# A change to a kernel

A Trainium2 kernel in Tile. Each change is traced through the code before it is run; then its result is given, and at the end why.

## The inputs

From the reference program:

~~~python
D_MODEL = 1024
BATCH = 1
SEQ = 512
DEPTH = 2
CHUNK = 64
Q_BLOCK = 128
N_A = DEPTH // 2
N_B = DEPTH - N_A
ALPHA = (2.0 * DEPTH) ** 0.25
BETA = (8.0 * DEPTH) ** -0.25
A_HEAD_DIM = 64
A_HEADS = D_MODEL // A_HEAD_DIM
LORA_W = 64
LORA_A = 64
LORA_G = 128
GN_EPS = 64e-5
B_HEAD_DIM = 64
B_HEADS = D_MODEL // (2 * B_HEAD_DIM)
SUBLN_EPS = 1e-5
REL_BUCKETS = 32
REL_MAX_DIST = 128
D_FF = 4 * D_MODEL
LN_EPS = 1e-5
kernel_name = "rwkv7_diffattn_yoco_deepnorm"
_drawn_inputs = setup_inputs
def setup_inputs(seed: int = 0) -> dict:
    key = jax.random.key(seed)
    ks = iter(jax.random.split(key, 40))
    d = D_MODEL
    f32 = jnp.float32
    def nrm(shape, s):
        return jax.random.normal(next(ks), shape, f32) * s
    x = jax.random.normal(next(ks), (BATCH, SEQ, d), f32)
    a_mu = jax.random.uniform(next(ks), (N_A, 6, d), f32)
    a_w_r = nrm((N_A, d, d), d ** -0.5)
    a_w_k = nrm((N_A, d, d), d ** -0.5)
    a_w_v = nrm((N_A, d, d), BETA * d ** -0.5)
    a_w_o = nrm((N_A, d, d), BETA * d ** -0.5)
    a_w0 = jax.random.uniform(next(ks), (N_A, d), f32, -6.0, 1.0)
    a_w1 = nrm((N_A, d, LORA_W), d ** -0.5)
    a_w2 = nrm((N_A, LORA_W, d), 0.5 * LORA_W ** -0.5)
    a_a0 = nrm((N_A, d), 0.1)
    a_a1 = nrm((N_A, d, LORA_A), d ** -0.5)
    a_a2 = nrm((N_A, LORA_A, d), 0.5 * LORA_A ** -0.5)
    a_g1 = nrm((N_A, d, LORA_G), d ** -0.5)
    a_g2 = nrm((N_A, LORA_G, d), LORA_G ** -0.5)
    a_k_k = 0.85 + nrm((N_A, d), 0.05)
    a_k_a = 1.0 + nrm((N_A, d), 0.05)
    a_r_k = nrm((N_A, A_HEADS, A_HEAD_DIM), 0.1)
    a_lnx_g = 1.0 + nrm((N_A, d), 0.05)
    a_lnx_b = nrm((N_A, d), 0.01)
    b_w_kv = jnp.concatenate([nrm((d, d), d ** -0.5), nrm((d, d), BETA * d ** -0.5)], axis=1)
    b_w_q = nrm((N_B, d, d), d ** -0.5)
    b_lam = nrm((N_B, 4, B_HEAD_DIM), 0.1)
    b_subln_g = 1.0 + nrm((N_B, 2 * B_HEAD_DIM), 0.05)
    b_w_o = nrm((N_B, d, d), BETA * d ** -0.5)
    rel_bias = nrm((REL_BUCKETS, B_HEADS), 0.5)
    mlp_w1 = nrm((DEPTH, d, D_FF), BETA * d ** -0.5)
    mlp_w2 = nrm((DEPTH, D_FF, d), BETA * D_FF ** -0.5)
    ln_g = 1.0 + nrm((DEPTH, 2, d), 0.05)
    ln_b = nrm((DEPTH, 2, d), 0.01)
    return {"x": x, "a_mu": a_mu, "a_w_r": a_w_r, "a_w_k": a_w_k, "a_w_v": a_w_v,
            "a_w_o": a_w_o, "a_w0": a_w0, "a_w1": a_w1, "a_w2": a_w2, "a_a0": a_a0,
            "a_a1": a_a1, "a_a2": a_a2, "a_g1": a_g1, "a_g2": a_g2, "a_k_k": a_k_k,
            "a_k_a": a_k_a, "a_r_k": a_r_k, "a_lnx_g": a_lnx_g, "a_lnx_b": a_lnx_b,
            "b_w_kv": b_w_kv, "b_w_q": b_w_q, "b_lam": b_lam, "b_subln_g": b_subln_g,
            "b_w_o": b_w_o, "rel_bias": rel_bias, "mlp_w1": mlp_w1, "mlp_w2": mlp_w2,
            "ln_g": ln_g, "ln_b": ln_b}
def setup_inputs(seed=0):
    import zlib
    import numpy as np
    out = dict(_drawn_inputs(seed))
    spreads = {}
    factors = {'a_w1': 8.0,
     'a_w2': 8.0,
     'a_a0': 6.934,
     'a_k_k': 20.461,
     'a_k_a': 5.46,
     'a_lnx_g': 5.964,
     'a_lnx_b': 34.443,
     'b_lam': 8.0,
     'b_subln_g': 4.683}
    for name, (base, spread) in spreads.items():
        noise = np.random.default_rng([zlib.crc32(name.encode()), seed]).standard_normal(out[name].shape)
        drawn = base * np.exp(spread * noise) if base else spread * noise
        out[name] = __import__('jax').numpy.asarray(drawn.astype(out[name].dtype))
    for name, factor in factors.items():
        out[name] = (out[name] * factor).astype(out[name].dtype)
    return out
~~~

## The kernel

This version passes the check below. Parts that the changes do not touch are left out, as marked.

~~~python
import math
from contextlib import ExitStack
import concourse.bass as bass
import concourse.tile as tile
from concourse import mybir
from concourse._compat import with_exitstack
F32 = mybir.dt.float32
F32R = mybir.dt.float32r
I32 = mybir.dt.int32
AF = mybir.ActivationFunctionType
ALU = mybir.AluOpType
AX = mybir.AxisListType
PSUM = bass.MemoryType.PSUM
DRAM = bass.MemoryType.DRAM
P = 128
D = 1024
T = 512
NT = T // P
NK = D // P
CH = 64
NCH = T // CH
HD = 64
NPAIR = 8
WCOL = 256
ALPHA = 4.0 ** 0.25
CDEC = math.exp(-0.5)
GN_EPS = 64e-5
LN_EPS = 1e-5
SUBLN_EPS = 1e-5
LAMBDA_INIT = 0.8 - 0.6 * math.exp(-0.3)
SCALE = HD ** -0.5
NEG = -1.0e30
C_ID = 0
C_MASK = 128
C_SEL = 256
C_B2 = 384
C_SM = 386
C_J = 898
NCST = 898 + 128
V_MU, V_W0, V_A0, V_KK, V_KA, V_RK, V_LG, V_LB = 0, 6, 7, 8, 9, 10, 11, 12
V_NG, V_NB = 13, 17
NVEC = 21
NAR = 1
NAFF = 1
IPOOL, FDVE, BDVE = "2", "3", ""
QB = (3, 2, 1, 0)
PLAN = "k0 r0 k1 F0 B0 F1 A0 B1 k2 A1 i0 k3 r1 m r2 r3 F2 B2 F3 v0 j0 A2 B3 s00 s01 A3 i1 v1 s02 F4 v2 s03 j1 B4 F5 v3 s04 s05 x A4 B5 s06 s07 A5 i2 F6 s10 B6 F7 A6 s11 B7 A7 i3 s12 s13 f00 f01 j2 s20 s14 f10 s21 s15 s22 s16 s23 s17 f11 j3 w0 s24 s30 f20 s25 s31 s26 s32 s27 s33 s34 f21 f30 w1 s35 s36 s37 f31"
HS, HI, HA, HF = 200, 3000, 300, 0
class Trunk:
    def __init__(self, ctx, tc, a):
        self.ctx, self.tc, self.nc, self.a = ctx, tc, tc.nc, a
        self.n = 0
        self.w4, self.nd = None, 0
    def pool(self, name, bufs=1, side=None, space=None, ctx=None):
        kw = {}
        if side is not None:
            kw["side"] = side
        if space is not None:
            kw["space"] = space
        if space is None:
            kw["reuse_waits"] = "tile"
        return (ctx or self.ctx).enter_context(self.tc.tile_pool(name=name, bufs=bufs, **kw))
    def t(self, pool, tag, shape, dt=F32, bufs=None):
        self.n += 1
        kw = {} if bufs is None else {"bufs": bufs}
        return pool.tile(list(shape), dt, tag=tag, name=f"{tag}_{self.n}", **kw)
    def mul(self, eng, out, in0, in1):
        return eng.tensor_tensor(out=out, in0=in0, in1=in1, op=ALU.mult)
    def rsqrt(self, pool, tag, v, shape, bufs=4, rows=P):
        nc = self.nc
        y = self.t(pool, tag, shape, bufs=bufs)[0:rows]
        w = self.t(pool, tag, shape, bufs=bufs)[0:rows]
        nc.vector.tensor_scalar(out=y.bitcast(I32), in0=v.bitcast(I32), scalar1=-0.5,
                                scalar2=1597463007.0, op0=ALU.mult, op1=ALU.add)
        for _ in range(3):
            nc.vector.tensor_tensor(out=w, in0=y, in1=y, op=ALU.mult)
            nc.vector.scalar_tensor_tensor(out=w, in0=w, scalar=-0.5, in1=v, op0=ALU.mult, op1=ALU.mult)
            nc.vector.scalar_tensor_tensor(out=y, in0=w, scalar=1.5, in1=y, op0=ALU.add, op1=ALU.mult)
        return y
    def split(self, hi, lo, src, lo_eng=None):
        self.nc.scalar.copy(out=hi, in_=src)
        (lo_eng or self.nc.vector).tensor_tensor(out=lo, in0=src, in1=hi, op=ALU.subtract)
    def unit(self, src, lo_eng=None):
        wp = self.wp
        if self.w4 is not None:
            self.nw += 1
            wp = self.w4 if self.nw % 8 >= 4 else wp
        hi = self.t(wp, "whi", [P, D], F32R)
        lo = self.t(wp, "wlo", [P, D], F32R)
        s = self.t(self.ws, "wst", [P, D])
        self.nc.sync.dma_start(out=s, in_=src)
        self.split(hi, lo, s, lo_eng)
        return hi, lo
    def weight(self, src, lo_eng=None):
        w = []
        for i in range(2):
            u = [z.rearrange("p (k c) -> p k c", c=WCOL) for z in self.unit(src[:, i * D:(i + 1) * D], lo_eng)]
            w += [(u[0][:, k], u[1][:, k]) for k in range(4)]
        return w
    def fourth(self, ph):
        self.w4, self.nw = self.pool("w4", 4, ctx=ph), -1
        ph.callback(lambda: setattr(self, "w4", None))
    def dense(self):
        self.nd += 1
        return self.t(self.psA, "as"[self.nd % 2], [P, T])
    def mm3(self, ps, lhs, rhs, first, last):
        (lh, ll), (rh, rl) = lhs, rhs
        mm = self.nc.tensor.matmul
        mm(ps, lh, rh, start=first, stop=False)
        mm(ps, lh, rl, start=False, stop=False)
        mm(ps, ll, rh, start=False, stop=last)
    def dbg(self, name, ap):
        d = self.a.get("dbg", {})
        if name in d:
            self.nc.sync.dma_start(out=d[name], in_=ap)
    def setup(self):
        nc, a = self.nc, self.a
        cp = self.pool("const")
        self.cp = cp
        self.cst = self.t(cp, "cst", [P, NCST])
        self.cv = self.t(cp, "cv", [P, NVEC, NK])
        nc.sync.dma_start(out=self.cv, in_=a["cvec"])
        nc.sync.dma_start(out=self.cst, in_=a["cst"])
        self.ident = self.cst[:, C_ID:C_ID + P]
        self.dr = self.pool("dr", space=DRAM)
    def wunit(self, src, kh, lo_eng=None):
        h = NK // 2
        hi = self.t(self.wp, "whi", [P, h, WCOL], F32R)
        lo = self.t(self.wp, "wlo", [P, h, WCOL], F32R)
        for i in range(0, h, 2):
            s = self.t(self.ws, "wst", [P, 2, WCOL])
            k0 = kh * h + i
            self.nc.sync.dma_start(out=s.rearrange("p k c -> p (k c)"), in_=src[:, k0 * WCOL:(k0 + 2) * WCOL])
            self.split(hi[:, i:i + 2], lo[:, i:i + 2], s, lo_eng)
        return hi, lo
    def rwkv(self):
        nc, a, tc = self.nc, self.a, self.tc
        V, S, G, PE = nc.vector, nc.scalar, nc.gpsimd, nc.tensor
        cst, cv = self.cst, self.cv
        self.kD = self.t(self.dr, "kD", [NPAIR, P, T])
        self.rD = self.t(self.dr, "rD", [NPAIR, P, T])
        self.vD = self.t(self.dr, "vD", [T, D])
        self.rnD = self.t(self.dr, "rnD", [16, T])
        self.ssD = self.t(self.dr, "ssD", [4, 4, T])
        nbD = self.t(self.dr, "nbD", [4, 16, 4, 32, 32])
        gbD = self.t(self.dr, "gbD", [4, 16, 4, 32, 32])
        self.yD = self.t(self.dr, "yD", [NPAIR, P, T])
        accD = self.t(self.dr, "accD", [NT, P, D])
        with ExitStack() as ph:
            psA = self.pool("psA", 2, space=PSUM, ctx=ph)
            psE = self.pool("psE", 2, space=PSUM, ctx=ph)
            psB = self.pool("psB", 2, space=PSUM, ctx=ph)
            lp = self.pool("lora", 1, ctx=ph)
            ip = self.pool("inv", 1, ctx=ph)
            ep = self.pool("ew", 1, ctx=ph)
            ar_ = self.pool("arena", 4, ctx=ph)
            wx = ph.enter_context(ExitStack())
            self.ws = self.pool("ws1", 3, ctx=wx)
            self.wp = self.pool("wp1", 2, ctx=wx)
            xc = ph.enter_context(ExitStack())
            xp = self.pool("xp", 1, side="right", ctx=xc)
            cvh = self.t(lp, "cvh", [P, 2, NK])
            S.activation(out=cvh, in_=cv[:, V_W0:V_A0 + 1, :], func=AF.Copy, scale=0.5)
            oka = self.t(lp, "oka", [P, NK])
            V.tensor_scalar(out=oka, in0=cv[:, V_KA, :], scalar1=-0.5, scalar2=1.0, op0=ALU.mult, op1=ALU.add)
            hka = self.t(lp, "hka", [P, NK])
            V.tensor_scalar_mul(hka, cv[:, V_KA, :], 0.5)
            nkk = self.t(lp, "nkk", [P, NK])
            V.tensor_scalar_mul(nkk, cv[:, V_KK, :], -1.0)
            self.rkb = self.t(lp, "rkb", [P, NK, 2])
            V.tensor_tensor(out=self.rkb, in0=cv[:, V_RK, :].unsqueeze(2).to_broadcast([P, NK, 2]),
                            in1=cst[:, C_B2:C_B2 + 2].unsqueeze(1).to_broadcast([P, NK, 2]), op=ALU.mult)
            self.half = self.t(lp, "half", [P, 2])
            V.memset(self.half[:, 0:1], 0.5)
            V.memset(self.half[:, 1:2], -0.5)
            self.hg = self.t(lp, "hg", [P, T])
            self.hwa = self.t(lp, "hwa", [P, T])
            self.cc = (cvh, hka, oka, nkk)
            cvm = self.t(lp, "cvm", [P, 6, NK])
            V.tensor_scalar(out=cvm, in0=cv[:, V_MU:V_MU + 6, :], scalar1=-1.0, scalar2=1.0, op0=ALU.mult, op1=ALU.add)
            def big(tag, shape, dt=F32):
                return self.t(ar_, tag, shape, dt)
            l1 = big("ba", [P, NK, 256])
            lts = [big("ba", [P, 4, T]) for _ in range(2)]
            lts = [t[:, j] for t in lts for j in range(4)]
            xt = self.t(xp, "xt", [P, NK, T + 1])
            V.memset(xt[:, :, 0:1], 0.0)
            for c in range(4):
                nc.sync.dma_start(out=xt[:, 2 * c:2 * c + 2, 1:T + 1], in_=a["xT"][:, 2 * c:2 * c + 2, :])
                nc.sync.dma_start(out=l1[:, 2 * c:2 * c + 2, :], in_=a["l1"][:, 2 * c:2 * c + 2, :])
            pw = self.t(psB, "ch", [P, T])
            pa = self.t(psB, "ch", [P, T])
            pg = self.t(psB, "yy", [P, T])
            n = 0
            for c in range(NK):
                x0 = xt[:, c, 1:T + 1]
                xx = lts[c % 2]
                G.tensor_tensor(out=xx, in0=xt[:, c, 0:T], in1=x0, op=ALU.subtract)
                for i, ps, c0, r in ((1, pw, 0, slice(0, 64)), (4, pa, 64, slice(64, P)), (5, pg, 128, slice(0, P))):
                    mx = lts[2 + n % 6]
                    n += 1
                    V.scalar_tensor_tensor(out=mx, in0=xx, scalar=cv[:, V_MU + i, c:c + 1], in1=x0,
                                           op0=ALU.mult, op1=ALU.add)
                    PE.matmul(ps[r, :], l1[:, c, c0:c0 + r.stop - r.start], mx, start=(c == 0), stop=(c == NK - 1))
            S.activation(out=self.hwa[0:64], in_=pw[0:64, :], func=AF.Tanh)
            S.activation(out=self.hg, in_=pg, func=AF.Sigmoid)
            S.copy(out=self.hwa[64:P], in_=pa[64:P, :])
            def mix(i, tag):
                his = [big(tag, [P, 4, T], F32R) for _ in range(2)]
                los = [big(tag, [P, 4, T], F32R) for _ in range(2)]
                his = [his[c // 4][:, c % 4, :] for c in range(NK)]
                los = [los[c // 4][:, c % 4, :] for c in range(NK)]
                for c in range(NK):
                    tmp = self.t(xp, "tmp", [P, T], bufs=3)
                    S.activation(out=tmp, in_=xt[:, c, 1:T + 1], func=AF.Copy, scale=cvm[:, i, c:c + 1])
                    V.scalar_tensor_tensor(out=tmp, in0=xt[:, c, 0:T], scalar=cv[:, V_MU + i, c:c + 1], in1=tmp,
                                           op0=ALU.mult, op1=ALU.add)
                    self.split(his[c], los[c], tmp)
                return his, los
            def proj_T(m, src):
                ps = [self.t(psA, "a", [P, T]) for _ in range(2)]
                for kh in range(2):
                    w = self.wunit(src, kh, G)
                    for h in range(2):
                        for k in range(4):
                            kk = 4 * kh + k
                            self.mm3(ps[h], tuple(z[:, k, h * P:(h + 1) * P] for z in w), (m[0][kk], m[1][kk]),
                                     kk == 0, kk == NK - 1)
                return ps
            mk = mix(2, "bb")
            mr = mix(0, "bc")
            def k_proj(g):
                ps = proj_T(mk, a["wk"][g])
                sqs = []
                for q in range(2):
                    p = 2 * g + q
                    ev = self.t(self.ws, "ev", [P, T], bufs=2)
                    V.tensor_copy(out=ev, in_=ps[q])
                    nc.sync.dma_start(out=self.kD[p], in_=ev)
                    sq = self.t(ep, "rnb", [P, T], bufs=2)
                    S.activation(out=sq, in_=ps[q], func=AF.Square, scale=cv[:, V_KK, p:p + 1])
                    sqs.append(sq)
                pss = self.t(psE, "e", [P, T])
                for q in range(2):
                    PE.matmul(pss[0:4, :], cst[:, C_SEL + 16 * q:C_SEL + 16 * q + 4], sqs[q], start=(q == 0), stop=(q == 1))
                ss = self.t(ep, "rnb", [P, T], bufs=2)
                V.tensor_scalar_max(ss[0:4], pss[0:4, :], 1e-24)
                s8 = self.t(lp, "s8", [P, CH], bufs=2)[0:32]
                nc.sync.dma_start(out=self.ssD[g], in_=ss[0:4])
                nc.sync.dma_start(out=s8, in_=self.ssD[g].rearrange("h (c t) -> (h c) t", t=CH))
                rn = self.rsqrt(lp, "rn", s8, [P, CH], 2, 32)
                nc.sync.dma_start(out=self.rnD[4 * g:4 * g + 4].rearrange("h (c t) -> (h c) t", t=CH), in_=rn)
            def r_proj(g):
                for h, ps in enumerate(proj_T(mr, a["wr"][g])):
                    ev = self.t(self.ws, "ev", [P, T], bufs=2)
                    S.copy(out=ev, in_=ps)
                    nc.sync.dma_start(out=self.rD[2 * g + h], in_=ev)
            def v_proj(g):
# ... lines 259 to 266 left out
                for i in range(2):
                    vr = self.t(self.ws, "ev", [P, 2, WCOL], bufs=2)
                    S.copy(out=vr, in_=ps[i])
                    nc.sync.dma_start(out=self.vD[2 * i * P:(2 * i + 2) * P, g * WCOL:(g + 1) * WCOL].rearrange("(b p) c -> p b c", p=P),
                                      in_=vr)
            grp, el, cm2 = {}, {}, None
            def start(g):
                tag = ("ba", "bc", "bb", "ba")[g]
                grp[g] = {"ab": big(tag, [P, 2, NCH, P]), "ra": [big(tag, [P, 2, NCH, P]) for _ in range(2)],
                          "nat": big(tag, [P, 2, NCH, P]), "pc": self.t(lp, "gpc", [P, 2, NCH], bufs=3),
                          "bon": self.t(lp, "bon", [P, NCH, 2], bufs=4)}
            def F(p):
                with tc.high_priority(offset=HA):
                    el[p] = self.front(ep, lp, pse, p)
            def B(p):
                with tc.high_priority(offset=HA):
                    el[p] = self.back(ep, lp, pse, p, el[p])
            def A(p):
                g, q = p // 2, p % 2
                if q == 0:
                    start(g)
                gd = grp[g]
                with tc.high_priority(offset=HA):
                    self.amat(pse, p, gd, el[p])
                    for half in range(2):
                        r0 = 64 * q + 32 * half
                        nc.sync.dma_start(out=nbD[g, :, 2 * q + half].rearrange("u s t -> s u t"),
                                          in_=gd["ab"].rearrange("p h c t -> p (h c) t")[r0:r0 + 32, :, 32 * half:32 * half + 32])
            def inv(g):
                with tc.high_priority(offset=HI):
                    self.inverse(ip, nbD[g], gbD[g], G if str(g) in IPOOL else V)
            def inv2(g):
                with tc.high_priority(offset=HI):
                    self.inverse2(cm, ((psB, "ch"), (psB, "yy"), (psA, "a"), (psA, "a"))[g], gbD[g], grp[g])
            pse = (psE, "e")
            acc = []
            def wo(g):
                if not acc:
                    for i in range(2):
                        acc.append(big("bc", [P, 2, D]))
                        nc.sync.dma_start(out=acc[i], in_=a["x"][256 * i:256 * i + 256, :].rearrange("(b p) c -> p b c", p=P))
                yhl = big("bc", [P, 2, 2, T], F32R)
                for q in range(2):
                    yt = self.t(ep, "k32", [P, T], bufs=2)
                    nc.sync.dma_start(out=yt, in_=self.yD[2 * g + q])
                    self.split(yhl[:, q, 0], yhl[:, q, 1], yt, G)
                for n in range(2):
                    ws = []
                    for q in range(2):
                        s = self.t(ep, "k32", [P, T], bufs=2)
                        nc.sync.dma_start(out=s, in_=a["wo"][2 * g + q, :, n * T:(n + 1) * T])
                        hi = self.t(ep, ("r32", "av")[n], [P, T], F32R, bufs=2)
                        lo = self.t(ep, ("rnb", "t1")[n], [P, T], F32R, bufs=2)
                        self.split(hi, lo, s, G)
                        ws.append((hi, lo))
                    for tt in range(NT):
                        ps = self.t(psA, "a", [P, T])
                        for q in range(2):
                            self.mm3(ps, tuple(yhl[:, q, i, tt * P:(tt + 1) * P] for i in range(2)), ws[q], q == 0, q == 1)
                        o = acc[tt // 2][:, tt % 2, n * T:(n + 1) * T]
                        V.scalar_tensor_tensor(out=o, in0=o, scalar=(ALPHA if g == 0 else 1.0), in1=ps, op0=ALU.mult, op1=ALU.add)
                        if g == 1:
                            nc.sync.dma_start(out=accD[tt, :, n * T:(n + 1) * T], in_=o)
            for step in PLAN.split():
                op, arg = step[0], step[1:]
                if op == "m":
                    mv = mix(3, "bb")
                    xc.close()
                    cm = self.pool("cm", 1, side="right", ctx=ph)
# ... lines 336 to 340 left out
                elif op == "s":
                    g, c = int(arg[0]), int(arg[1])
                    if c == 0:
                        grp[g]["yr"] = self.t(cm2, "yr", [P, NCH, 2, HD], bufs=2 if g else 1)
                    with tc.high_priority(offset=HS):
                        self.chunk(psB, cm, c, g, grp[g])
                elif op == "f":
                    with tc.high_priority(offset=HF):
                        self.finish(cm2, psE, int(arg[0]), grp[int(arg[0])], int(arg[1]))
                else:
                    {"k": k_proj, "r": r_proj, "v": v_proj, "F": F, "B": B, "A": A, "i": inv, "j": inv2, "w": wo}[op](int(arg))
        rp = self.pool("res", 1)
# ... lines 353 to 360 left out
        with ExitStack() as ph:
# ... lines 362 to 365 left out
            for p in range(4, 8):
                yt = self.t(yp, "yt", [P, NT, P], bufs=2)
                nc.sync.dma_start(out=yt.rearrange("p a b -> p (a b)"), in_=self.yD[p])
                hi = self.t(yp, "yh", [P, NT, P], F32R, bufs=4)
                lo = self.t(yp, "yl", [P, NT, P], F32R, bufs=4)
                self.split(hi, lo, yt)
                ys.append((hi, lo))
            for i in range(NT):
                nc.sync.dma_start(out=self.acc[i], in_=accD[i])
            for t2 in range(2):
# ... lines 376 to 382 left out
                for tt in range(2):
                    for n in range(2):
                        o = self.acc[2 * t2 + tt][:, n * T:(n + 1) * T]
                        nc.vector.tensor_tensor(out=o, in0=o, in1=pss[tt][n], op=ALU.add)
                    self.ln(0, gb, 2 * t2 + tt, False)
    def amat(self, pse, p, gd, d):
        q = p % 2
        nc, cst = self.nc, self.cst
        V, S, PE = nc.vector, nc.scalar, nc.tensor
        ru, rv = slice(64 * q, 64 * q + 64), slice(64 - 64 * q, 128 - 64 * q)
        ra, nat = gd["ra"][q], gd["nat"][:, q]
        mask = cst[:, C_MASK:C_MASK + P].unsqueeze(1).to_broadcast([P, 4, P])
        for h in range(2):
            hs = slice(64 * h, 64 * h + 64)
# ... lines 397 to 404 left out
                    PE.matmul(ps[:, c, :], d["bk"][hs, 4 * b + c].rearrange("p a t -> p (a t)"),
                              d["ar"][hs, 4 * b + c].rearrange("p a t -> p (a t)"), start=True, stop=True)
                V.tensor_tensor(out=gd["ab"][ru, h, cs, :], in0=ps[ru], in1=mask[ru], op=ALU.mult)
                V.tensor_tensor(out=ra[rv, h, cs, :], in0=ps[rv], in1=mask[rv], op=ALU.mult)
        for b in range(2):
            ps = self.t(*pse, [P, 4, P])
            for c in range(4):
                PE.transpose(ps[:, c, :], d["bk"][:, 4 * b + c].rearrange("p a t -> p (a t)"), self.ident)
            S.copy(out=nat[:, 4 * b:4 * b + 4], in_=ps)
        pb = self.t(*pse, [P, NCH, 2])
        for c in range(NCH):
            PE.matmul(pb[ru, c, :], d["rk"][:, c * CH:(c + 1) * CH], self.rkb[:, p], start=True, stop=True)
        S.copy(out=gd["bon"][ru], in_=pb[ru])
    def vload(self, cm, c, g):
        r = []
        for q in range(2):
            rv = slice(64 - 64 * q, 128 - 64 * q)
            t = self.t(cm, "uv", [P, 2, HD], bufs=8)
            self.nc.sync.dma_start(out=t[rv].rearrange("p h d -> p (h d)"),
                                   in_=self.vD[c * CH:(c + 1) * CH, (2 * g + q) * P:(2 * g + q + 1) * P])
            if c == 0:
                self.nc.vector.memset(t[64 * q:64 * q + 64], 0.0)
            r.append(t)
        return r
    def inverse(self, ip, nbD, gbD, E):
        nc = self.nc
        V, S, G, PE = nc.vector, nc.scalar, nc.gpsimd, nc.tensor
        NU = self.t(ip, "nu", [P, 32, 32], bufs=2)
        GU = self.t(ip, "gu", [P, 16, 32], bufs=2)
        nc.sync.dma_start(out=GU, in_=self.a["i32"])
        nb = nbD.rearrange("u b s t -> (u b) (s t)")
        nc.sync.dma_start(out=NU.rearrange("p s t -> p (s t)"),
                          in_=bass.AP(tensor=nb.tensor, offset=nb.offset, ap=[[0, 2], [1024, 64], [1, 1024]]))
        for s in range(31):
            n, m = 31 - s, s // 2 + 1
            tm = self.t(ip, "gtm", [P, 144], bufs=3)
            tmv = tm[:, 0:m * n].rearrange("p (i t) -> p i t", t=n)
            gv = GU[:, 0:m, s + 1:32]
            E.tensor_tensor(out=tmv, in0=GU[:, 0:m, s:s + 1].to_broadcast([P, m, n]),
                            in1=NU[:, s:s + 1, s + 1:32].to_broadcast([P, m, n]), op=ALU.mult)
            E.tensor_tensor(out=gv, in0=gv, in1=tmv, op=ALU.add)
        for r in range(2):
            nc.sync.dma_start(out=gbD.rearrange("u b (j r) t -> r (u b) j t", r=2)[r], in_=GU[64 * r:64 * r + 64])
    def inverse2(self, ip, pse, gbD, gd):
        nc = self.nc
        V, S, G, PE = nc.vector, nc.scalar, nc.gpsimd, nc.tensor
        gt = self.t(ip, "gt", [P, 16, 32])
        gf = self.t(ip, "gf", [P, 16, CH], bufs=2)
        gd["gf"] = gf
        half = [(slice(64 * q + 32 * f, 64 * q + 32 * f + 32), q, f) for q in range(2) for f in range(2)]
        nc.sync.dma_start(out=gt, in_=gbD.rearrange("u b s t -> (b s) u t"))
        for R, q, f in half:
            S.copy(out=gf[R, :, 32 * f:32 * f + 32], in_=gt[R])
            if f == 1:
                G.memset(gf[R, :, 0:32], 0.0)
        gn = self.t(ip, "gn", [P, 16, 32], bufs=2)
        V.transpose(out=gn.rearrange("p u t -> p (u t)"), in_=gt.rearrange("p u t -> p (u t)"))
        ab = gd["ab"].rearrange("p h c t -> p (h c) t")
        ps = self.t(*pse, [P, 16, 32])
        for u in range(16):
            for q in range(2):
                R1, R2 = half[2 * q][0], half[2 * q + 1][0]
                PE.matmul(ps[R2, u, :], ab[R1, u, 32:64], gn[R1, u, :], start=True, stop=True)
        zs = self.t(ip, "gn", [P, 16, 32], bufs=2)
        S.copy(out=zs[half[1][0]], in_=ps[half[1][0]])
        V.tensor_copy(out=zs[half[3][0]], in_=ps[half[3][0]])
        ps = self.t(*pse, [P, 16, 32])
        for u in range(16):
            for q in range(2):
                R1, R2 = half[2 * q][0], half[2 * q + 1][0]
                PE.matmul(ps[R1, u, :], zs[R2, u, :], gt[R2, u, :], start=True, stop=True)
        S.copy(out=gf[half[0][0], :, 32:64], in_=ps[half[0][0]])
        V.tensor_copy(out=gf[half[2][0], :, 32:64], in_=ps[half[2][0]])
    def front(self, ep, lp, pse, p):
        nc, cst = self.nc, self.cst
        V, S, PE = nc.vector, nc.scalar, nc.tensor
        cols = slice(p * P, (p + 1) * P)
        cvh, hka, oka, nkk = self.cc
        wa = self.t(lp, "wa", [P, P], bufs=2)
        nc.sync.dma_start(out=wa[0:64], in_=self.a["w2"][:, cols])
        nc.sync.dma_start(out=wa[64:P], in_=self.a["a2"][:, cols])
# ... lines 486 to 490 left out
        for h in range(2):
            nc.sync.dma_start(out=rnb[64 * h:64 * h + 64], in_=self.rnD[2 * p + h:2 * p + h + 1, :].to_broadcast([64, T]))
        ps = self.t(*pse, [P, T])
        PE.matmul(ps, wa[0:64], self.hwa[0:64], start=True, stop=True)
        cs = self.t(ep, "t1", [P, T], bufs=2)
        S.activation(out=cs, in_=ps, func=AF.Tanh, bias=cvh[:, 0, p:p + 1], scale=0.5)
        S.activation(out=cs, in_=cs, func=AF.Identity, scale=0.5, bias=self.half[:, 0:1])
        V.tensor_tensor_scan(cs, cst[:, C_SM:C_SM + T], cs, 0.0, ALU.mult, ALU.add)
        E1 = self.t(ep, "e1", [P, NCH, CH + 1], bufs=2)
        V.memset(E1[:, :, 0:1], 1.0)
        cs3 = cs.rearrange("p (c t) -> p c t", t=CH)
        S.activation(out=E1[:, :, 1:CH + 1], in_=cs3, func=AF.Exp, scale=-CDEC)
        S.activation(out=cs, in_=cs, func=AF.Exp, scale=CDEC)
        ps = self.t(*pse, [P, T])
        PE.matmul(ps, wa[64:P], self.hwa[64:P], start=True, stop=True)
        av = self.t(ep, "av", [P, T], bufs=2)
        S.activation(out=av, in_=ps, func=AF.Tanh, bias=cvh[:, 1, p:p + 1], scale=0.5)
        kf = self.t(ep, "kf", [P, T])
        S.activation(out=kf, in_=av, func=AF.Identity, scale=hka[:, p:p + 1], bias=oka[:, p:p + 1])
        S.activation(out=av, in_=av, func=AF.Identity, scale=-0.5, bias=self.half[:, 1:2])
        V.scalar_tensor_tensor(out=rnb, in0=k32, scalar=nkk[:, p:p + 1], in1=rnb, op0=ALU.mult, op1=ALU.mult)
        V.tensor_tensor(out=k32, in0=k32, in1=kf, op=ALU.mult)
        return k32, r32, rnb, E1, cs, av
    def back(self, ep, lp, pse, p, f):
        nc, cst, cv = self.nc, self.cst, self.cv
        V, S, G, PE = nc.vector, nc.scalar, nc.gpsimd, nc.tensor
        q = p % 2
        k32, r32, rnb, E1, Ei, av = f
        def c3(t):
            return t.rearrange("p (c t) -> p c t", t=CH)
        ar = self.t(ep, "ar", [P, NCH, 2, CH], bufs=NAR)
        bk = self.t(ep, "bk", [P, NCH, 2, CH], bufs=NAR)
        E = V if str(p) in BDVE else G
        self.mul(E, ar[:, :, 0, :], c3(rnb), E1[:, :, 0:CH])
        self.mul(E, ar[:, :, 1, :], c3(r32), E1[:, :, 1:CH + 1])
        V.tensor_tensor(out=av, in0=rnb, in1=av, op=ALU.mult)
        V.tensor_tensor(out=bk[:, :, q, :], in0=c3(av), in1=c3(Ei), op=ALU.mult)
        V.tensor_tensor(out=bk[:, :, 1 - q, :], in0=c3(k32), in1=c3(Ei), op=ALU.mult)
        pc = self.t(ep, "pc", [P, NCH], bufs=4)
        V.tensor_copy(out=pc.unsqueeze(2), in_=E1[:, :, CH:CH + 1])
        self.mul(E, r32, r32, k32)
        return {"ar": ar, "bk": bk, "pc": pc, "rk": r32}
    def chunk(self, psB, cm, c, g, gd):
        nc = self.nc
        V, S, G, PE = nc.vector, nc.scalar, nc.gpsimd, nc.tensor
# ... lines 536 to 540 left out
        R = [slice(0, 64), slice(64, P)]
        QH = [(q, h) for q in range(2) for h in range(2)]
        HQ = [(q, h) for h in range(2) for q in range(2)]
        if not last:
            nxt = self.vload(cm, c + 1, g)
            if c:
                sp_ = self.t(cm, "sps", [P, 2, HD], bufs=2)
                for q in range(2):
                    self.mul(G, sp_[R[q]], sv[q][R[q]], pc[R[q], :, c:c + 1].to_broadcast([64, 2, HD]))
        ch = self.t(psB, "ch", [P, 3, 2, HD])
        yy = self.t(psB, "yy", [P, 2, HD])
# ... lines 552 to 556 left out
        S.copy(out=rs, in_=ch[:, 0])
# ... lines 558 to 561 left out
        if not last:
            for q, h in QH:
                PE.matmul(ch[R[q], 2, h, :], nat[:, q, c, 64 * h:64 * h + 64], sv[q][:, h, :], start=True, stop=True)
            for q, h in QH:
                if c:
                    V.scalar_tensor_tensor(out=nxt[q][R[q], h], in0=ch[R[q], 2, h], scalar=pc[R[q], h, c:c + 1],
                                           in1=sp_[R[q], h], op0=ALU.mult, op1=ALU.add)
                else:
                    V.tensor_scalar_mul(nxt[q][R[q], h], ch[R[q], 2, h], pc[R[q], h, c:c + 1])
            gd["sv"] = nxt
        for q, h in HQ:
            PE.matmul(yy[R[q], h, :], ab[R[q], h, c, CH:2 * CH], sv[q][R[q], h, :], start=False, stop=(h == 1))
        S.copy(out=gd["yr"][:, c], in_=yy)
    def finish(self, cm, psE, g, gd, b):
        nc, a, cv = self.nc, self.a, self.cv
        V, S, G, PE = nc.vector, nc.scalar, nc.gpsimd, nc.tensor
        E = V if str(g) in FDVE else G
# ... lines 579 to 590 left out
        def bc(t):
            return t.unsqueeze(2).to_broadcast([P, 8, HD])
        self.mul(G, v3, v3, bc(gd["bon"][:, cs].rearrange("p c h -> p (c h)")))
        m = self.t(cm, "gm", [P, 8], bufs=2)
        V.tensor_reduce(out=m, in_=y3, axis=AX.X, op=ALU.add)
        V.tensor_scalar_mul(m, m, 1.0 / HD)
        E.tensor_tensor(out=y3, in0=y3, in1=bc(m), op=ALU.subtract)
        s2 = self.t(cm, "gs2", [P, 8], bufs=2)
        sq = self.t(psE, "e", [P, 8, HD])
        S.activation(out=sq, in_=y3, func=AF.Square)
        V.tensor_reduce(out=s2, in_=sq, axis=AX.X, op=ALU.add)
        V.tensor_scalar(out=s2, in0=s2, scalar1=1.0 / HD, scalar2=GN_EPS, op0=ALU.mult, op1=ALU.add)
        rs = self.rsqrt(cm, "gr", s2, [P, 8], 4)
        self.mul(E, y3, y3, bc(rs))
# ... lines 605 to 608 left out
        for q in range(2):
            p = 2 * g + q
            S.activation(out=yt[:, q], in_=pt[:, :, 64 * q:64 * q + 64], func=AF.Identity,
                         scale=cv[:, V_LG, p:p + 1], bias=cv[:, V_LB, p:p + 1])
        pv = self.t(psE, "e", [P, 4, P])
        for c in range(4):
            PE.transpose(pv[:, c, :], vr[:, c, :], self.ident)
        for q in range(2):
            V.tensor_tensor(out=yt[:, q], in0=yt[:, q], in1=pv[:, :, 64 * q:64 * q + 64], op=ALU.add)
        pg = self.t(psE, "e", [P, 2, 256])
        for q in range(2):
            PE.matmul(pg[:, q], gd["g2"][:, q], self.hg[:, 256 * b:256 * b + 256], start=True, stop=True)
        y2 = yt.rearrange("p q c t -> p q (c t)")
        V.tensor_tensor(out=y2, in0=y2, in1=pg, op=ALU.mult)
        nc.sync.dma_start(out=self.yD[2 * g:2 * g + 2, :, 256 * b:256 * b + 256].rearrange("q p t -> p q t"), in_=y2)
    def half_out(self, w, lhs, tt, n, scale):
        ps = self.dense()
        for k in range(NK):
            self.mm3(ps[:, 0:WCOL], lhs(k, tt), w[k], k == 0, k == NK - 1)
        o = self.acc[tt][:, n * WCOL:(n + 1) * WCOL]
        self.nc.vector.scalar_tensor_tensor(out=o, in0=o, scalar=scale, in1=ps[:, 0:WCOL], op0=ALU.mult, op1=ALU.add)
    def outproj(self, w4, lhs, scale, i, final=False):
        ws = [self.weight(w4[n]) for n in range(4)]
        gb = self.ln_gb(i)
        for tt in range(NT):
            for n in range(4):
                self.half_out(ws[n], lhs, tt, n, scale)
            self.ln(i, gb, tt, final)
    def ln_gb(self, i):
        gb = self.t(self.lnp, "gb", [P, 2, D])
        self.nc.sync.dma_start(out=gb[:, 0, :], in_=self.a["lng"][i:i + 1, :].to_broadcast([P, D]))
        self.nc.sync.dma_start(out=gb[:, 1, :], in_=self.a["lnb"][i:i + 1, :].to_broadcast([P, D]))
        return gb
    def ln(self, i, gb, tt, final):
        nc, a, lp = self.nc, self.a, self.lnp
        V, S, G, PE = nc.vector, nc.scalar, nc.gpsimd, nc.tensor
        x = self.acc[tt]
        st = self.t(lp, "st", [P, 2, 6], bufs=2)
        for j in range(2):
            V.bn_stats(out=st[:, j, :], in_=x[:, j * T:(j + 1) * T])
        mv = self.t(lp, "mv", [P, 2], bufs=2)
        V.bn_aggr(out=mv, in_=st)
        v = self.t(lp, "ve", [P, 1], bufs=2)
        V.tensor_scalar_add(v, mv[:, 1:2], LN_EPS)
        r = self.rsqrt(lp, "lr", v, [P, 1])
        g2, b2 = (z.rearrange("p (j t) -> p j t", j=2) for z in (gb[:, 0, :], gb[:, 1, :]))
        x2 = x.rearrange("p (j t) -> p j t", j=2)
        def affine(j):
            V.scalar_tensor_tensor(out=x2[:, j], in0=x2[:, j], scalar=mv[:, 0:1], in1=g2[:, j], op0=ALU.subtract, op1=ALU.mult)
            V.scalar_tensor_tensor(out=x2[:, j], in0=x2[:, j], scalar=r, in1=b2[:, j], op0=ALU.mult, op1=ALU.add)
        def normalise(j):
            nm = self.t(lp, "nm", [P, 1], bufs=2)
            V.scalar_tensor_tensor(out=nm, in0=mv[:, 0:1], scalar=-1.0, in1=r, op0=ALU.mult, op1=ALU.mult)
            S.activation(out=x2[:, j], in_=x2[:, j], func=AF.Identity, scale=r, bias=nm)
        if final:
            for j in range(2):
                affine(j)
                nc.sync.dma_start(out=a["out"][tt * P:(tt + 1) * P, j * T:(j + 1) * T], in_=x2[:, j])
            return
        for j in range(2):
            if j < NAFF:
                affine(j)
            else:
                normalise(j)
            ps = self.t(self.psT, "t", [P, 4, P])
            for c in range(4):
                PE.transpose(ps[:, c, :], x2[:, j, c * P:(c + 1) * P], self.ident)
            if j >= NAFF:
                for c in range(4):
                    k = 4 * j + c
                    S.activation(out=ps[:, c, :], in_=ps[:, c, :], func=AF.Identity,
                                 scale=self.cv[:, V_NG + i, k:k + 1], bias=self.cv[:, V_NB + i, k:k + 1])
                self.mul(G, x2[:, j], x2[:, j], g2[:, j])
                G.tensor_tensor(out=x2[:, j], in0=x2[:, j], in1=b2[:, j], op=ALU.add)
            self.split(self.xh[j][:, :, tt * P:(tt + 1) * P], self.xl[j][:, :, tt * P:(tt + 1) * P], ps)
    def xk(self, k):
        return self.xh[k // 4][:, k % 4, :], self.xl[k // 4][:, k % 4, :]
    def proj_T(self, w, c0, ps, t0=0, t1=T):
        for k in range(NK):
            xh, xl = self.xk(k)
            self.mm3(ps[:, t0:t1], (w[k][0][:, c0:c0 + P], w[k][1][:, c0:c0 + P]), (xh[:, t0:t1], xl[:, t0:t1]),
                     k == 0, k == NK - 1)
    def proj_halves(self, ws):
        out = [self.dense() for _ in range(2 * len(ws))]
        for t0 in (0, 256):
            for i, ps in enumerate(out):
                self.proj_T(ws[i // 2], i % 2 * P, ps, t0, t0 + 256)
        return out
    def mlp(self, l, i, final=False):
        nc, a = self.nc, self.a
        V, S, G = nc.vector, nc.scalar, nc.gpsimd
# ... lines 700 to 704 left out
                def act(ps):
                    r = self.t(hp, "r", [P, T], bufs=2)
                    S.activation(out=r, in_=ps, func=AF.Relu)
                    hh = self.t(hp, "hh", [P, T], F32R, bufs=16)
                    hl = self.t(hp, "hl", [P, T], F32R, bufs=16)
                    S.activation(out=hh, in_=r, func=AF.Square)
                    self.mul(G, r, r, r)
                    V.tensor_tensor(out=hl, in0=r, in1=hh, op=ALU.subtract)
                    hs.append((hh, hl))
# ... lines 714 to 724 left out
                def lhs(k, tt):
                    return tuple(z[:, tt * P:(tt + 1) * P] for z in hs[k])
# ... lines 727 to 733 left out
    def attention(self):
        nc, a = self.nc, self.a
        V, S, G, PE = nc.vector, nc.scalar, nc.gpsimd, nc.tensor
        with ExitStack() as ph:
            ap = self.pool("att", 1, ctx=ph)
            psO = self.pool("psO", 2, space=PSUM, ctx=ph)
            def ps_a():
                return self.t(self.psA, "a", [P, T])
# ... lines 742 to 768 left out
            R = [slice(0, 64), slice(64, P)]
# ... lines 770 to 805 left out
            def bias(h):
                bt = self.t(ap, "bt", [P, T], bufs=2)
                br = self.t(ap, "br", [P, 256], bufs=2)
                src = bD[h, 256:512]
                nc.sync.dma_start(out=br, in_=bass.AP(tensor=src.tensor, offset=src.offset, ap=[[1, P], [1, 256]]))
                ps = self.t(self.psA, "s", [P, T])
                PE.matmul(ps[:, 0:256], self.cst[:, C_J:C_J + P], br, start=True, stop=True)
                S.copy(out=bt[:, 256:T], in_=ps[:, 0:256])
                V.tensor_tensor(out=bt[:, T - P:T], in0=bt[:, T - P:T], in1=am, op=ALU.add)
                V.tensor_copy(out=bt[:, 0:256], in_=bt[:, 256:257].to_broadcast([P, 256]))
                return bt
# ... lines 817 to 874 left out
            def rows(hs):
                return [(h, self.unit(a["wo2"][h], G)) for h in hs]
            def out(us, tt, scale):
                for n in range(2):
                    ps = ps_a()
                    for h, (wh, wl) in us:
                        self.mm3(ps, tuple(z[:, tt, :] for z in ys[h]), (wh[:, n * T:(n + 1) * T], wl[:, n * T:(n + 1) * T]),
                                 h == us[0][0], h == us[-1][0])
                    o = self.acc[tt][:, n * T:(n + 1) * T]
                    V.scalar_tensor_tensor(out=o, in0=o, scalar=scale, in1=ps, op0=ALU.mult, op1=ALU.add)
            def out_all(hs, scale):
                us = rows(hs)
                for tt in range(NT):
                    out(us, tt, scale)
# ... lines 889 to 904 left out
def trunk_kernel(ctx: ExitStack, tc: tile.TileContext, a):
    tr = Trunk(ctx, tc, a)
    tr.setup()
    tr.rwkv()
    tr.mlp(0, 1)
    tr.attention()
    tr.mlp(1, 3, True)
# ... lines 912 to 914 left out
    def cols(w):
        k, n = w.shape
        return np.ascontiguousarray(w.reshape(k // 1024, NK, P, n // WCOL, WCOL).transpose(0, 3, 2, 1, 4)
                                    ).reshape(k // 1024, n // WCOL, P, NK * WCOL)
    def chan(v):
        return v.reshape(-1, NK, P).transpose(2, 0, 1)
# ... lines 921 to 928 left out
    l1 = np.concatenate([f["a_w1"][0], f["a_a1"][0], f["a_g1"][0]], axis=1)
# ... lines 930 to 945 left out
    cst = np.zeros((P, NCST), np.float32)
# ... lines 947 to 958 left out
    i32 = np.eye(32, dtype=np.float32)
    o["i32"] = np.concatenate([np.broadcast_to(i32[r::2], (64, 16, 32)) for r in range(2)])
    return o
def build(inputs, dbg=None):
# ... lines 963 to 966 left out
    for n, v in layout(inputs).items():
        v = np.ascontiguousarray(v)
        arrays[f"in_{n}"] = v
        a[n] = nc.dram_tensor(f"in_{n}", v.shape, mybir.dt.from_np(v.dtype), kind="ExternalInput").ap()
    a["out"] = nc.dram_tensor("out_0", (T, D), F32, kind="ExternalOutput").ap()
# ... lines 972 to 974 left out
def kernel(**inputs):
    from concourse.bass_utils import run_bass_kernel_spmd
    nc, arrays = build(inputs)
    r = run_bass_kernel_spmd(nc, [arrays], core_ids=[0])
    return r.results[0]["out_0"].reshape(1, T, D)
~~~

## The check

Each version is built for the chip and then run in the instruction-level simulator with its race detector on. The run must end, and the outputs must be finite and agree with the reference within bounds. A version can fail by a data race, a semaphore race, a deadlock, NaN or inf, wrong values, a read of memory that it has not written, or a refusal by the build. The simulator fills memory that was never written with NaN and refuses most reads of bytes that still belong to an earlier tile. Tile gives a tile its slot at its first write; tiles of one tag take their slots in the order in which the code first writes them, while other ready work may be reordered; a deadlock over slots is found when the kernel is built. The race detector takes semaphore waits and drains, with what follows from them, as order. Queue order serves between TensorE's matmuls and transposes, except in the row-tile case below; on another engine it does not order a compute instruction's write after an earlier compute instruction's read, whatever the distance. It also counts as data races, when nothing orders them, two engines on one PSUM bank and 32-partition quadrant, reads included; two matmuls from different row tiles of one tiling mode into one bank and quadrant; and two Pool instructions in which different Q7 cores both read or both write the same 16 partitions, the cores being counted from each operand's start partition. A wait on an engine's compute instruction covers its earlier compute instructions. Most reads of SBUF or PSUM bytes last written under another tensor's name are refused, padding included.

## Change 1, to the kernel above

~~~diff
--- before.py
+++ after.py
@@ -120,7 +120,6 @@
         self.cst = self.t(cp, "cst", [P, NCST])
         self.cv = self.t(cp, "cv", [P, NVEC, NK])
         nc.sync.dma_start(out=self.cv, in_=a["cvec"])
-        nc.sync.dma_start(out=self.cst, in_=a["cst"])
         self.ident = self.cst[:, C_ID:C_ID + P]
         self.dr = self.pool("dr", space=DRAM)
     def wunit(self, src, kh, lo_eng=None):
@@ -168,16 +167,12 @@
             nkk = self.t(lp, "nkk", [P, NK])
             V.tensor_scalar_mul(nkk, cv[:, V_KK, :], -1.0)
             self.rkb = self.t(lp, "rkb", [P, NK, 2])
-            V.tensor_tensor(out=self.rkb, in0=cv[:, V_RK, :].unsqueeze(2).to_broadcast([P, NK, 2]),
-                            in1=cst[:, C_B2:C_B2 + 2].unsqueeze(1).to_broadcast([P, NK, 2]), op=ALU.mult)
             self.half = self.t(lp, "half", [P, 2])
             V.memset(self.half[:, 0:1], 0.5)
             V.memset(self.half[:, 1:2], -0.5)
             self.hg = self.t(lp, "hg", [P, T])
             self.hwa = self.t(lp, "hwa", [P, T])
             self.cc = (cvh, hka, oka, nkk)
-            cvm = self.t(lp, "cvm", [P, 6, NK])
-            V.tensor_scalar(out=cvm, in0=cv[:, V_MU:V_MU + 6, :], scalar1=-1.0, scalar2=1.0, op0=ALU.mult, op1=ALU.add)
             def big(tag, shape, dt=F32):
                 return self.t(ar_, tag, shape, dt)
             l1 = big("ba", [P, NK, 256])
@@ -185,12 +180,33 @@
             lts = [t[:, j] for t in lts for j in range(4)]
             xt = self.t(xp, "xt", [P, NK, T + 1])
             V.memset(xt[:, :, 0:1], 0.0)
-            for c in range(4):
-                nc.sync.dma_start(out=xt[:, 2 * c:2 * c + 2, 1:T + 1], in_=a["xT"][:, 2 * c:2 * c + 2, :])
-                nc.sync.dma_start(out=l1[:, 2 * c:2 * c + 2, :], in_=a["l1"][:, 2 * c:2 * c + 2, :])
+            for c0, c1 in ((0, 1), (1, 2), (2, 4), (4, 6), (6, 8)):
+                nc.sync.dma_start(out=xt[:, c0:c1, 1:T + 1], in_=a["xT"][:, c0:c1, :])
+                nc.sync.dma_start(out=l1[:, c0:c1, :], in_=a["l1"][:, c0:c1, :])
+            nc.sync.dma_start(out=cst, in_=a["cst"])
+            V.tensor_tensor(out=self.rkb, in0=cv[:, V_RK, :].unsqueeze(2).to_broadcast([P, NK, 2]),
+                            in1=cst[:, C_B2:C_B2 + 2].unsqueeze(1).to_broadcast([P, NK, 2]), op=ALU.mult)
+            def mix(i, tag):
+                his = [big(tag, [P, 4, T], F32R) for _ in range(2)]
+                los = [big(tag, [P, 4, T], F32R) for _ in range(2)]
+                his = [his[c // 4][:, c % 4, :] for c in range(NK)]
+                los = [los[c // 4][:, c % 4, :] for c in range(NK)]
+                for c in range(NK):
+                    mix1(i, c, his[c], los[c])
+                return his, los
+            def mix1(i, c, hi, lo, xx=None):
+                tmp = self.t(xp, "tmp", [P, T], bufs=3)
+                x0 = xt[:, c, 1:T + 1]
+                if xx is None:
+                    xx = tmp
+                    G.tensor_tensor(out=xx, in0=xt[:, c, 0:T], in1=x0, op=ALU.subtract)
+                V.scalar_tensor_tensor(out=tmp, in0=xx, scalar=cv[:, V_MU + i, c:c + 1], in1=x0, op0=ALU.mult, op1=ALU.add)
+                self.split(hi, lo, tmp)
             pw = self.t(psB, "ch", [P, T])
             pa = self.t(psB, "ch", [P, T])
             pg = self.t(psB, "yy", [P, T])
+            mk = [[big("bb", [P, 4, T], F32R) for _ in range(2)] for _ in range(2)]
+            mk = [[z[c // 4][:, c % 4, :] for c in range(NK)] for z in mk]
             n = 0
             for c in range(NK):
                 x0 = xt[:, c, 1:T + 1]
@@ -202,21 +218,11 @@
                     V.scalar_tensor_tensor(out=mx, in0=xx, scalar=cv[:, V_MU + i, c:c + 1], in1=x0,
                                            op0=ALU.mult, op1=ALU.add)
                     PE.matmul(ps[r, :], l1[:, c, c0:c0 + r.stop - r.start], mx, start=(c == 0), stop=(c == NK - 1))
+                mix1(2, c, mk[0][c], mk[1][c], xx)
             S.activation(out=self.hwa[0:64], in_=pw[0:64, :], func=AF.Tanh)
-            S.activation(out=self.hg, in_=pg, func=AF.Sigmoid)
+            S.activation(out=self.hg, in_=pg, func=AF.Tanh, scale=0.5)
+            G.tensor_scalar(out=self.hg, in0=self.hg, scalar1=0.5, scalar2=0.5, op0=ALU.mult, op1=ALU.add)
             S.copy(out=self.hwa[64:P], in_=pa[64:P, :])
-            def mix(i, tag):
-                his = [big(tag, [P, 4, T], F32R) for _ in range(2)]
-                los = [big(tag, [P, 4, T], F32R) for _ in range(2)]
-                his = [his[c // 4][:, c % 4, :] for c in range(NK)]
-                los = [los[c // 4][:, c % 4, :] for c in range(NK)]
-                for c in range(NK):
-                    tmp = self.t(xp, "tmp", [P, T], bufs=3)
-                    S.activation(out=tmp, in_=xt[:, c, 1:T + 1], func=AF.Copy, scale=cvm[:, i, c:c + 1])
-                    V.scalar_tensor_tensor(out=tmp, in0=xt[:, c, 0:T], scalar=cv[:, V_MU + i, c:c + 1], in1=tmp,
-                                           op0=ALU.mult, op1=ALU.add)
-                    self.split(his[c], los[c], tmp)
-                return his, los
             def proj_T(m, src):
                 ps = [self.t(psA, "a", [P, T]) for _ in range(2)]
                 for kh in range(2):
@@ -227,7 +233,6 @@
                             self.mm3(ps[h], tuple(z[:, k, h * P:(h + 1) * P] for z in w), (m[0][kk], m[1][kk]),
                                      kk == 0, kk == NK - 1)
                 return ps
-            mk = mix(2, "bb")
             mr = mix(0, "bc")
             def k_proj(g):
                 ps = proj_T(mk, a["wk"][g])
@@ -293,8 +298,10 @@
                         nc.sync.dma_start(out=nbD[g, :, 2 * q + half].rearrange("u s t -> s u t"),
                                           in_=gd["ab"].rearrange("p h c t -> p (h c) t")[r0:r0 + 32, :, 32 * half:32 * half + 32])
             def inv(g):
+                GU = self.t(ip, "gu", [P, 16, 32], bufs=2)
+                nc.sync.dma_start(out=GU, in_=a["i32"])
                 with tc.high_priority(offset=HI):
-                    self.inverse(ip, nbD[g], gbD[g], G if str(g) in IPOOL else V)
+                    self.inverse(ip, GU, nbD[g], gbD[g], G if str(g) in IPOOL else V)
             def inv2(g):
                 with tc.high_priority(offset=HI):
                     self.inverse2(cm, ((psB, "ch"), (psB, "yy"), (psA, "a"), (psA, "a"))[g], gbD[g], grp[g])
@@ -426,12 +433,10 @@
                 self.nc.vector.memset(t[64 * q:64 * q + 64], 0.0)
             r.append(t)
         return r
-    def inverse(self, ip, nbD, gbD, E):
+    def inverse(self, ip, GU, nbD, gbD, E):
         nc = self.nc
         V, S, G, PE = nc.vector, nc.scalar, nc.gpsimd, nc.tensor
         NU = self.t(ip, "nu", [P, 32, 32], bufs=2)
-        GU = self.t(ip, "gu", [P, 16, 32], bufs=2)
-        nc.sync.dma_start(out=GU, in_=self.a["i32"])
         nb = nbD.rearrange("u b s t -> (u b) (s t)")
         nc.sync.dma_start(out=NU.rearrange("p s t -> p (s t)"),
                           in_=bass.AP(tensor=nb.tensor, offset=nb.offset, ap=[[0, 2], [1024, 64], [1, 1024]]))
~~~

### Trace

1. Hunks in order.
 - `setup`: the load of `cst` is removed. `self.ident` remains as a slice.
 - `rwkv` head: the `rkb` product and the `cvm` tile (pool `lora`) are removed from this place.
 - Load loop: four pairs of DMAs become five, over (0,1), (1,2), (2,4), (4,6), (6,8). The `cst` load and the `rkb` product follow. `mix` moves up, and `mix1` is new.
 - `mk`: four `bb` arena tiles are named before the LoRA loop and filled inside it.
 - Loop tail: `mix1(2, c, ...)` is added.
 - `hg`: Sigmoid becomes Tanh plus a Pool `tensor_scalar`.
 - `inv`: the `gu` tile and its load leave `inverse` and the high-priority block.

2. Does anything read `cst` before its new load? Between `setup` and the new line the printed reads are of `cv` only: `cvh`, `oka`, `hka`, `nkk`. The other compute lines are memsets of `half` and of column 0 of `xt`. `self.ident = self.cst[:, C_ID:C_ID + P]` only forms a view. The first data read is `cst[:, C_B2:C_B2 + 2]`, one line after the DMA. The local `cst` is the same tile as `self.cst`, so the name agrees, and the whole [128, 1026] range is written. `rkb` is first read in `amat`, far later. This closes on the placement of the DMA.

3. Do the new load slices cover everything? The ranges are 0, 1, 2-3, 4-5 and 6-7, which is eight planes, each once. `xt[:, 0:1, 1:513]` takes [128,1,512] from `xT`, and `l1[:, 0:1, :]` takes [128,1,256]. Column 0 comes from `V.memset(xt[:, :, 0:1], 0.0)`, disjoint from columns 1-512. The later loop reuses the name `c0` for LoRA columns 0, 64 and 128, but assigns it afresh per tuple, so nothing stale is used.

4. Names and closures: `mix` calls `mix1`, defined just below it. The first call of `mix` is `mr = mix(0, "bc")`, after both exist. `big`, `xt`, `xp`, `G` and `cv` are bound earlier. The only printed user of `cvm` was the old `mix`. Part of `v_proj` and the lines after the pool `cm` are left out, so a use there cannot be excluded, but nothing printed points to one.

5. Slots of `bb`, 4 buffers. Each tile is 4 × 512 × 4 = 8192 bytes, as before. Trip c=0 writes `mk[0][0]` (hi tile 0, plane 0) and `mk[1][0]` (lo tile 0, plane 0). Trip c=3 writes plane 3 of the same two tiles. Trip c=4 first writes the second hi tile and the second lo tile, making four. Trip c=7 writes their plane 3. The naming order is hi, hi, lo, lo while the write order is hi, lo, hi, lo; does that trap a slot? All four fit in four slots, so no tile waits on another. The next `bb` user is `mix(3, "bb")` at `m`, after `k3` in `PLAN`, whose matmuls are the last readers of `mk`. No cycle is formed.

6. The `ba` tag holds `l1` and the two `lts` tiles, so three of four slots. The `lts` tiles now have one further reader, `mix1` through `xx`. They are needed next by `start(0)` at A0, and none of their readers depends on A0. Closed.

7. Lifetime of `xx`: c=0 writes `lts[0]` on Pool, three Vector ops read it, then `mix1` reads it. c=1 uses `lts[1]`. c=2 writes `lts[0]` again, which must follow the c=0 `mix1` read on Vector. Those are traced accesses of one tile, so the generated semaphores order Pool after Vector. At c=7 `xx` is `lts[1]` with the same pattern after c=5. `mx` cycles through `lts[2]` to `lts[7]` with `n % 6`. `mix1` does not touch `n`, so n runs 0 to 23 as before.

8. `tmp`, 3 buffers: in the loop it is first written by the Vector op and read by `split` (Scalar copy, then Vector subtract). The fourth `tmp` waits for those reads of the first. In `mix`, `xx = tmp`, Pool writes it, and Vector rewrites it in place with equal patterns. Is the in-place form safe? Input and output have the same [128,512] unit-step pattern, and two SBUF inputs bar the 2-port modes, so no half-split overlap arises. All inputs start at partition 0, hence in one quadrant. On Pool each core keeps its own 16 partitions.

9. Values of the mix: old, x·(1−mu) + mu·prev; new, (prev−x)·mu + x. They are equal apart from fp32 rounding. Index 2 for `mk`, 0 for `mr` and 3 for `mv` are unchanged. The hi/lo split still rebuilds `tmp`.

10. The gate: sigmoid(z) = 0.5·tanh(z/2) + 0.5. Scalar reads `pg` in PSUM with `scale=0.5`, and Pool then applies ×0.5 and +0.5 to `self.hg`. Does Pool touch PSUM? No, `hg` is a `lora` tile in SBUF, of fp32. The in-place pattern is identical, and the read-after-write across Scalar and Pool is a traced dependency. The only printed reader is the `g2` matmul in `finish`, later in code order, so it sees the scaled value.

11. PSUM: `pw`, `pa`, `pg` keep their tags (`ch`, `ch`, `yy`), which are three tiles that never share a bank. `mix1` touches no PSUM, so the accumulation groups over c=0..7 keep their start and stop flags.

12. `GU` move: `inv` names the tile, loads it by `a["i32"]` ([128,16,32]), and passes it into `inverse(self, ip, GU, nbD, gbD, E)`; the argument order matches the call. Slots: g=0 and g=1 take two, and g=2 waits for g=0's last reads, the two `gbD` stores. Could the lower-priority load of g=2 block work that g=0 needs on the sync queue? It gets its slot only at its first write, after the release of g=0's tile. That release depends on no later step. The high-priority loop of g merely waits for its own load. `nu` and `gtm` are unchanged, and no path from `GU` back to itself appears.

13. Space: `cvm` goes away, no tag is added, and `gu` keeps its size and pool. SBUF use shrinks slightly, so no refusal for space follows.

14. Weighing: no fault was found. The riskiest new access is the late-loaded `cst`, closed by `nc.sync.dma_start(out=cst, in_=a["cst"])` standing before its first read. Next come the early `bb` writes, closed by four slots for four tiles. The residual risk is an unseen use of `cvm` or a builder limit on Pool `tensor_scalar`, which neither the code nor the Trainium skill suggests. The forecast is a pass.

Verdict before the run: it passes the check (chance of passing: 92 in 100).

### Result

The version passed the check.

## Why change 1 passed

A near version read memory that it had not written, or went out of bounds:

~~~text
RuntimeError: Attempt to read data for sbuf tensor cst_1_58 (id: 6) accessed memory that's uninitialized
~~~

From that version to this one:

~~~diff
--- before.py
+++ after.py
@@ -168,6 +168,4 @@
             V.tensor_scalar_mul(nkk, cv[:, V_KK, :], -1.0)
             self.rkb = self.t(lp, "rkb", [P, NK, 2])
-            V.tensor_tensor(out=self.rkb, in0=cv[:, V_RK, :].unsqueeze(2).to_broadcast([P, NK, 2]),
-                            in1=cst[:, C_B2:C_B2 + 2].unsqueeze(1).to_broadcast([P, NK, 2]), op=ALU.mult)
             self.half = self.t(lp, "half", [P, 2])
             V.memset(self.half[:, 0:1], 0.5)
@@ -187,4 +185,6 @@
                 nc.sync.dma_start(out=l1[:, c0:c1, :], in_=a["l1"][:, c0:c1, :])
             nc.sync.dma_start(out=cst, in_=a["cst"])
+            V.tensor_tensor(out=self.rkb, in0=cv[:, V_RK, :].unsqueeze(2).to_broadcast([P, NK, 2]),
+                            in1=cst[:, C_B2:C_B2 + 2].unsqueeze(1).to_broadcast([P, NK, 2]), op=ALU.mult)
             def mix(i, tag):
                 his = [big(tag, [P, 4, T], F32R) for _ in range(2)]
~~~

The place most easily broken is the constant tile `cst`. The change deletes its load from `setup` and issues it only after the ten `xt` and `l1` DMAs. Between the two places stood one data read: the `rkb` product, which takes `cst[:, C_B2:C_B2 + 2]`. The change moves that product below `nc.sync.dma_start(out=cst, in_=a["cst"])`, so the write precedes every printed data read in code order and Tile makes the Vector instruction wait for the DMA. `self.ident = self.cst[:, C_ID:C_ID + P]` only forms a view.

The near version had the late load but left the product in its old place. It stopped with "Attempt to read data for sbuf tensor cst_1_58 ... accessed memory that's uninitialized". The two versions differ only in where those two lines stand, so this product is the read that met unwritten bytes. A dependency is drawn from an earlier write to a later read; no wait can fetch a write that the code places afterwards. That the simulator refuses such a read is the stated rule of the check, and the message confirms it.

The other moves also hold. Four `bb` tiles fill four slots before `mix(3, "bb")`, which follows `k3`. `xx` is shared through traced accesses. `GU` is loaded before `inverse` reads it.

On a chip. No chip run of this version is shown, and a pass in the simulator leaves that open.

The trace in hindsight. The forecast was right. Step 2 decided it: it found that `cst[:, C_B2:C_B2 + 2]` is the first data read and comes after the DMA. The result settles the residual doubts of step 14: no left-out line needs the removed `cvm`, and the builder accepts the Pool `tensor_scalar` on `hg`. It also settles step 12's question about slots for `gu`. Step 4 rested in part on left-out lines and said so.

To carry over. When a load of a shared constant tile is moved later, list every data read of that tile between the old and the new place, setup products of small slices included, and check that each now stands after the load in code order.
